# A change to a kernel

A Trainium2 kernel in raw Bass. Each change is traced through the code before it is run; then its result is given, and at the end why.

## The inputs

From the reference program:

~~~python
D_MODEL = 1024
BATCH = 1
SEQ = 512
DEPTH = 2
DEC_BATCH = 8
DEC_SEQ = 1
PAST_LEN = 1024
PAGE_SIZE = 128
DN_HEADS = 4
DN_DK = 128
DN_DV = 128
DN_CONV = 4
DN_CHUNK = 64
DA_HEADS = 4
DA_DH = 64
DA_DV = 2 * DA_DH
FFN_DIM = ((8 * D_MODEL // 3 + 127) // 128) * 128
PLE_DIM = 256
Q_BLOCK = 128
RMS_EPS = 1e-6
DN_QK = DN_HEADS * DN_DK
DN_V = DN_HEADS * DN_DV
DN_CONV_CH = 2 * DN_QK + DN_V
DA_QK = DA_HEADS * 2 * DA_DH
DA_V = DA_HEADS * DA_DV
IN_WIDTHS = (DN_CONV_CH, DN_V, DN_HEADS, DN_HEADS, DA_QK, DA_QK, DA_V, D_MODEL, D_MODEL)
D_IN = DN_CONV_CH + DN_V + 2 * DN_HEADS + 2 * DA_QK + DA_V + 2 * D_MODEL
kernel_name = "hybrid_deltanet_diffattn_macaron_step"
~~~

The reference program's inputs, by name, type and shape:

~~~text
x_prompt: float32 [1, 512, 1024]
x_sample: float32 [8, 1, 1024]
cache_k: float32 [2, 80, 128, 4, 128]
cache_v: float32 [2, 80, 128, 4, 128]
state_delta: float32 [2, 8, 4, 128, 128]
state_conv: float32 [2, 8, 3, 1536]
page_table: int32 [8, 8]
p_prompt: float32 [2, 1, 512, 256]
p_sample: float32 [2, 8, 1, 256]
norm_ffn1: float32 [2, 1024]
ffn1_w1: float32 [2, 1024, 2816]
ffn1_w3: float32 [2, 1024, 2816]
ffn1_w2: float32 [2, 2816, 1024]
norm_mix: float32 [2, 1024]
w_in: float32 [2, 1024, 5640]
dn_conv_w: float32 [2, 4, 1536]
dn_a_log: float32 [2, 4]
dn_dt_bias: float32 [2, 4]
dn_norm: float32 [2, 128]
da_lambda_q1: float32 [2, 64]
da_lambda_k1: float32 [2, 64]
da_lambda_q2: float32 [2, 64]
da_lambda_k2: float32 [2, 64]
da_norm: float32 [2, 128]
w_a: float32 [2, 512, 1024]
w_b: float32 [2, 512, 1024]
w_o: float32 [2, 1024, 1024]
norm_ffn2: float32 [2, 1024]
ffn2_w1: float32 [2, 1024, 2816]
ffn2_w3: float32 [2, 1024, 2816]
ffn2_w2: float32 [2, 2816, 1024]
norm_ple: float32 [2, 1024]
w_ple_gate: float32 [2, 1024, 1024]
w_ple: float32 [2, 256, 1024]
norm_final: float32 [1024]
~~~

## The kernel

This version passes the check below. Parts that the changes do not touch are left out, as marked.

~~~python
import math
from contextlib import ExitStack
import numpy as np
import concourse.bass as bass
from concourse import mybir
ALU = mybir.AluOpType
ACT = mybir.ActivationFunctionType
AXX = mybir.AxisListType.X
F32 = mybir.dt.float32
R32 = mybir.dt.float32r
I32 = mybir.dt.int32
P = 128
D = 1024
KD = D // P
SEQ = 512
NSEQ = 8
T = SEQ + NSEQ
HT = T // 2
DEPTH = 2
H = 4
# ... lines 21 to 35 left out
U_CONV, U_Z, U_Q, U_K, U_V, NU = 0, 12, 16, 20, 24, 28
SCALE = HD ** -0.5
NEG = -1.0e30
C_ID, C_ONE, C_SLOPE, C_LI, C_OML, C_EPS, NCC = 0, 128, 256, 260, 262, 264, 266
# ... lines 40 to 44 left out
LV = 6
# ... lines 46 to 49 left out
M_CMAT = M_BIAS + PAST
M_OWN = M_CMAT + NSEQ * H
# ... lines 52 to 55 left out
NCM = M_SM + 4
# ... lines 57 to 105 left out
        self.sem, self.steps, self.iters, self.bias, self.count = sem, steps, iters, bias, 0
    def at(self, step, layer, i=0):
        n = len(self.steps)
        return layer * (self.iters * n) + i * n + (self.bias + self.steps.index(step) + 1)
    def on(self, step, layer):
        self.count = self.count + 1
        assert self.at(step, layer) == self.bias + self.count, (step, layer, self.count)
        return self.sem
# ... lines 114 to 116 left out
def hybrid_trunk(nc, A, O):
    ctx = ExitStack()
    with ctx:
        base = [(nc.sbuf_base + 31) // 32 * 32]
        def at(name, shape, dt, offset):
            return nc.alloc_sbuf_tensor_at(name, shape, dt, offset=offset)
# ... lines 123 to 144 left out
        CC = sb("CC", [P, NCC])
# ... lines 146 to 152 left out
        pt_at = top.at
# ... lines 154 to 157 left out
        tb_at = top.at
        tb = sb("tb", [P, 2, T])
        PTh = at("PTh", [P, 2, T], R32, top.at - size([P, 2, T]))
        g_at = top.at
# ... lines 162 to 166 left out
        U = mix.sb("U", [P, NU, T])
        cm_at = mix.at
        CM = mix.sb("CM", [P, NCM])
# ... lines 170 to 182 left out
        dq = mix.sb("dq", [P, NSEQ, H, 2])
        dv, qk, bk = (mix.sb(n, [P, NSEQ, H]) for n in ("dv", "qk", "bk"))
        ucol, ocol = mix.sb("ucol", [P, 4, H]), mix.sb("ocol", [P, 4, H])
        qa = mix.sb("qa", [P, H, 32])
        ownx = mix.sb("ownx", [P, NSEQ])
        own, mxs, nms, eo, ls, cf = (mix.sb(n, [P, 1]) for n in ("own", "mxs", "nms", "eo", "ls", "cf"))
# ... lines 189 to 218 left out
        S, Sd, vn = hr.sb("S", [P, 2, H, P]), hr.sb("Sd", [P, H, P]), hr.sb("vn", [P, 2, 2 * P])
        assert hr.at <= raw_at
        aT = at("aT", [P, 4, SEQ], F32, pt_at)
        assert tmp_at + size([P, 2, T]) >= pt_at + 8192
        st = (st0, st1)
        Lx, Lb = (at(n, [P, SEQ], F32, tmp_at + 2048 * m) for m, n in enumerate(("Lx", "Lb")))
# ... lines 225 to 234 stand in the diff
        Mh = at("Mh", [P, KD, T], R32, g_at + 8 * T * 4)
        sg = at("sg", [P, 2, KD, T], F32, cm_at)
        Ml = at("Ml", [P, KD, T], R32, cm_at)
        assert cm_at + 2 * KD * T * 4 <= end
        z = Region(g_at)
# ... lines 240 to 242 left out
        pg = at("pg", [P, 2, 2, T], F32, g_at)
        pu = at("pu", [P, KD, T], F32, g_at + 4 * T * 4)
        yr = Region(g_at)
        yT = yr.sb("yT", [P, KD, T])
        ps = ctx.enter_context(nc.psum_tensor("ps", [P, 8, 512], F32))
        ident = CC[:, C_ID:C_ID + P]
        ones = CC[:, C_ONE:C_ONE + P]
        eps = CC[:, C_EPS:C_EPS + 1]
        def sem(name):
            return ctx.enter_context(nc.semaphore(name))
# ... lines 253 to 282 left out
        def track(name, steps, iters=1, bias=0):
            return Track(sem(name), steps.split(), iters, bias)
        levels = range(1, LV)
        loads, late_loads = sem("loads"), sem("late_loads")
        first_hi, first_lo = sem("first_hi"), sem("first_lo")
        x_load = [sem(f"x_load{n}") for n in range(4)]
        start_dve, start_act = sem("start_dve"), sem("start_act")
        y_ready = sem("y_ready")
# ... lines 291 to 297 stand in the diff
        t_dve = track("t_dve", "csam ba bt ax g kdx sexp sab")
        t_act = track("t_act", "csam w beta softplus decays asam")
        t_pool = track("t_pool", "w")
        l_act = track("l_act", "sq0 sq1 rt0 rt1", 4)
        l_pe = track("l_pe", "sum0 sum1", 4)
        l_dve = track("l_dve", "n0 n1", 4)
        def per(steps, *of):
# ... lines 305 to 311 stand in the diff
                      + " ".join(f"w{l}0 w{l}1 u{l}0 u{l}1" for l in levels) + " o0 o1 o2 o3")
        d_pool = track("d_pool", " ".join(f"m{l}0 m{l}1" for l in range(LV)))
# ... lines 314 to 320 stand in the diff
        NI = 4 * H
        def item(i):
            return f"{i // 4}{i % 4}"
        def stage(i, turned, tok, now, out):
            return ((f" {out}{(i - 6) // 4}" if i >= 6 and i % 4 == 2 else "") + (f" {turned}{item(i - 2)}" if i > 1 else "")
                    + (f" {tok}{i // 4}" if i < NI and i % 4 == 1 and i > 1 else "") + (f" {now}{item(i)}" if i < NI else ""))
        a_pe = track("a_pe", "vt0" + "".join(stage(i, "at", "vt", "score", "out") for i in range(NI + 2)) + " out3")
        a_dve = track("a_dve", " ".join((f"attn{item(i - 1)} " if i else "") + (f"max{item(i)}" if i < NI else "") for i in range(NI + 1)))
        a_act = track("a_act", "vt0" + "".join(stage(i, "at", "vt", "exp", "out") for i in range(NI + 2)) + " out3")
        n_act = track("n_act", " ".join(f"rt{k - 1} sq{k} yh{k - 1}" if k else "sq0" for k in range(8)) + " rt7 yh7")
# ... lines 331 to 339 left out
        def cache_pages(sp_, cache, L, t):
            s, half = (t % NSEQ, t // NSEQ) if t < 16 else ((t - 16) // 2, t % 2)
# ... lines 342 to 349 left out
        def _(sp_):
            def load(L, n, p, src, cols=2048):
                sp_.wait_ge(split_done, L * NB + (n + 1))
                half = cols // 2
                for a0 in (0, half):
                    sp_.dma_start(raw[:, p, a0:a0 + half], src[:, a0:a0 + half]).then_inc(raw_ready[p], 16)
            def dyn(w, L, i):
                return w[L, bass.ds(i, 1)].rearrange("o p c -> p (o c)")
            def ffn(L, nb, up, down, first=0):
# ... lines 359 to 361 left out
                with sp_.Fori(0, KD) as i:
                    for hf in range(2):
                        load(L, nb + KF + 2 * i + hf, hf, dyn(down, L, 2 * i + hf), cols=11 * P)
# ... lines 365 to 367 left out
            def state_load(L, b):
                sp_.dma_start(st[b][:, :, :], A["state_delta"][L, 4 * b:4 * b + 4].rearrange("s h k v -> k s h v")
                              ).then_inc(st_load[b], 16)
# ... lines 371 to 377 stand in the diff
            x_in(0)
            sp_.dma_start(par[:, :], A["par"][:, 0:G_LAM]).then_inc(loads, 16)
            for n in range(1, 4):
# ... lines 381 to 385 left out
            for L in range(DEPTH):
# ... lines 387 to 389 left out
                sp_.dma_start(CM[:, :], A["const_mix"]).then_inc(cm_load, 16)
# ... lines 391 to 395 left out
                sp_.dma_start(O["conv_tail"][L], rawtail[:, :, :]).then_inc(tail_out, 16)
                sp_.dma_start(O["conv_old"][L], scin[:, :, 8:24]).then_inc(tail_out, 16)
                seq(L, B_IN + 10, B_IN + 14)
                sp_.wait_ge(evac, L * NE + 42 + FREE)
                sp_.dma_start(O["kv"][L], U[:, U_K:U_K + 2 * H, :]).then_inc(kv_out, 16)
# ... lines 401 to 409 left out
                for t in range(2, 4):
                    cache_pages(sp_, A["cache_k"], L, t)
# ... lines 412 to 418 stand in the diff
                    cache_pages(sp_, A["cache_v"], L, t)
# ... lines 420 to 426 stand in the diff
                    sp_.dma_start(O["delta_prompt"][L, 0, b:H:2].rearrange("h k v -> k h v"), Sfin[:, 2 * b:2 * b + 2, :]
                                  ).then_inc(s_out, 16)
# ... lines 429 to 448 left out
                sp_.dma_start(O["y"][:, 2 * n:2 * n + 2, :], yT[:, 2 * n:2 * n + 2, :]).then_inc(outs, 16)
            sp_.wait_ge(outs, 64)
# ... lines 451 to 457 stand in the diff
            return x.unsqueeze(1).broadcast_to([P, H, P])
        def bank4(b):
# ... lines 460 to 480 left out
        def _(pe):
# ... lines 482 to 572 left out
            for L in range(DEPTH):
# ... lines 574 to 624 left out
                def decay(G):
                    pe.wait_ge(d_dve.sem, d_dve.at(f"z{G}", L))
                    if G:
                        pe.wait_ge(d_act.sem, d_act.at("l0", L))
                    else:
                        pe.wait_ge(l_act.sem, l_act.at("rt1", L, 3))
                    nc.tensor.matmul(ps[:, 4, :], CM[:, M_GT:M_GT + P], Zx[:, :], start=True, stop=True).then_inc(d_pe.on(f"e{G}", L), 1)
                def grams(G):
                    if G:
                        pe.wait_ge(d_dve.sem, d_dve.at("nt0", L))
# ... lines 635 to 642 left out
                    last.then_inc(d_pe.on(f"qk{G}", L), 1)
                def expand(G, b):
                    if G or b:
                        pe.wait_ge(d_act.sem, d_act.at("x00" if b and not G else f"x{G}0" if b else "x01", L))
# ... lines 647 to 651 left out
                def tokens(p):
# ... lines 653 to 655 left out
                    else:
                        pe.wait_ge(d_dve.sem, d_dve.at(f"kd{p - 2}", L))
                        pe.wait_ge(d_act.sem, d_act.at(f"vt{p - 2}", L))
# ... lines 659 to 670 left out
                def invert_first(G):
                    pe.wait_ge(d_pool.sem, d_pool.at(f"m0{G}", L))
                    if G:
                        pe.wait_ge(d_dve.sem, d_dve.at("kd3", L))
                        pe.wait_ge(d_act.sem, d_act.at("vt2", L))
                    else:
                        pe.wait_ge(d_act.sem, d_act.at("x11", L))
                        pe.wait_ge(d_dve.sem, d_dve.at("nt1", L))
# ... lines 679 to 683 left out
                    cells(TB[G], n0, lambda r, c: CM[r, M_I64:M_I64 + CH], False, False).then_inc(d_pe.on(f"t0{G}", L), 1)
                def invert_low(l, G):
                    pe.wait_ge(d_pool.sem, d_pool.at(f"m{l}{G}", L))
                    pe.wait_ge(d_dve.sem, d_dve.at(f"t{l - 1}{G}", L))
                    if l > 1:
                        pe.wait_ge(d_act.sem, d_act.at(f"w{l - 1}{G}", L))
                    cells(WB[G], NTl[:, G, l % 2, :], lambda r, c: Tm[r, G, c], True, True).then_inc(d_pe.on(f"w{l}{G}", L), 1)
                def invert(l, G):
                    pe.wait_ge(d_act.sem, d_act.at(f"w{l}{G}", L))
                    pe.wait_ge(d_act.sem, d_act.at(f"u{l - 1}{G}", L))
                    if l < LV - 1:
                        cells(TB[G], Ui[:, G, :], lambda r, c: W[r, G, c], False, l == LV - 2).then_inc(d_pe.on(f"t{l}{G}", L), 1)
                    cells(UB[G], W[:, G, :], lambda r, c: Ui[r, G, c], False, l == LV - 1).then_inc(d_pe.on(f"u{l}{G}", L), 1)
                def kcd(G):
                    pe.wait_ge(d_act.sem, d_act.at(f"u5{G}", L))
                    for x in range(4):
                        for h in range(H):
                            b = h % 2
# ... lines 702 to 722 stand in the diff
                    tr(ps[0:16, 3, 192:320], ucol[:, :, :].rearrange("p s h -> p (s h)")).then_inc(s_pe.on(f"t{b}", L), 1)
                def state_outer(b, s):
                    pe.wait_ge(s_dve.sem, s_dve.at(f"o{b}{s - 1}" if s else f"m{b}", L))
                    nc.tensor.matmul(ps[:, 3, :], bkm[:, s, :], Uz[:, :, :].rearrange("p h c -> p (h c)"), start=True, stop=True
# ... lines 727 to 740 stand in the diff
                                                start=s == 0, stop=s == NSEQ - 1)
                    last.then_inc(q_pe.on(f"k{t}", L), 1)
                def probs():
                    pe.wait_ge(q_dve.sem, q_dve.at("c", L))
                    pe.wait_ge(d_dve.sem, d_dve.at("kc0", L))
                    for g in range(NPAGE):
                        nc.tensor.matmul(ps[:, 7, 32 * g:32 * g + 32], Es[:, g * P:(g + 1) * P], Cm[:, :], start=True, stop=True)
                    nc.tensor.matmul(ps[:, 7, 256:288], ones, Co[:, :], start=True, stop=True).then_inc(q_pe.on("p", L), 1)
                def value(j):
                    s, half = j // 2, j % 2
                    cache_ready(pe, L, 16 + j)
                    if j == 0:
                        pe.wait_ge(q_dve.sem, q_dve.at("pz", L))
                        pe.wait_ge(s_dve.sem, s_dve.at("o13", L))
                    for g in range(4):
                        last = nc.tensor.matmul(ps[32 * g:32 * g + 32, 3, :], Pz[:, 4 * half + g, 32 * s:32 * s + 32], kb[j % 4][:, g, :],
                                                start=j == 0, stop=j == 15)
                    last.then_inc(q_pe.on(f"v{j}", L), 1)
                def sample_out():
# ... lines 760 to 763 left out
                    last.then_inc(q_pe.on("so", L), 1)
                def att_tok(h):
                    if h:
                        pe.wait_ge(a_act.sem, a_act.at(f"at{h - 1}3", L))
                    else:
                        pe.wait_ge(q_dve.sem, q_dve.at("max", L))
# ... lines 770 to 772 left out
                def att_scores(h, q):
# ... lines 774 to 776 left out
                    else:
                        pe.wait_ge(d_dve.sem, d_dve.at("kc0", L))
# ... lines 779 to 789 left out
                def att_out(h):
                    pe.wait_ge(a_act.sem, a_act.at(f"at{h}3", L))
                    if h:
                        pe.wait_ge(a_act.sem, a_act.at(f"out{h - 1}", L))
                    else:
                        pe.wait_ge(q_dve.sem, q_dve.at("pz", L))
                    for t in range(4):
                        last = nc.tensor.matmul(ps[:, 7, t * P:SEQ], vtok[:, h % 2, t * P:(t + 1) * P], aT[:, t, t * P:SEQ],
                                                start=t == 0, stop=t == 3)
                    last.then_inc(a_pe.on(f"out{h}", L), 1)
                def scan_new(n):
                    G, x = n // 4, n % 4
                    if n:
                        pe.wait_ge(d_dve.sem, d_dve.at(f"s{n - 1}", L))
                    else:
                        pe.wait_ge(d_dve.sem, d_dve.at("kc1", L))
                        pe.wait_ge(d_act.sem, d_act.at("u51", L))
# ... lines 807 to 815 left out
                    last.then_inc(d_pe.on(f"vn{n}", L), 1)
                def scan_state(n):
                    pe.wait_ge(d_dve.sem, d_dve.at(f"vn{n}", L))
                    if n % 2 == 0 and n:
                        pe.wait_ge(d_act.sem, d_act.at(f"o{n // 2 - 1}", L))
# ... lines 821 to 824 left out
                    last.then_inc(d_pe.on(f"ds{n}", L), 1)
# ... lines 826 to 845 left out
                decay(1)
                grams(1)
                expand(1, 0)
# ... lines 849 to 886 stand in the diff
                        att_out((i - 6) // 4)
                    if i > 1:
                        att_tr(*divmod(i - 2, 4))
                    if i < NI:
# ... lines 891 to 894 left out
                    if i > 1 and i % 2 == 0 and i <= NI:
                        scan_out(i // 2 - 1)
                    if i < NI:
                        if i > 1 and i % 4 == 1:
                            att_tok(i // 4)
# ... lines 900 to 910 stand in the diff
                pe.wait_ge(d_act.sem, d_act.at("o3", L))
                def head_sum(k):
# ... lines 913 to 917 left out
                    for c in range(2):
                        last = nc.tensor.matmul(ps[:, 4 + 2 * (k % 2) + c, 0:HT], ones, tb[:, k % 2, c * HT:(c + 1) * HT],
                                                start=True, stop=True)
                    last.then_inc(n_pe.on(f"sum{k}", L), 1)
                def gate_mid(j):
                    head_sum(j)
                    if j == 0:
                        pe.wait_ge(q_dve.sem, q_dve.at("o", L))
# ... lines 926 to 978 left out
        def _(act):
            def A_(out, in_, func, **kw):
                return nc.scalar.activation(out, in_, func, **kw)
            def hi(L, n, p, i_half, cols=2048):
                act.wait_ge(block_done, L * NB + n + 1)
                act.wait_ge(raw_ready[p], L * (NB // 2 * 32) + i_half * 32 + 32)
                A_(whi[:, p, 0:cols], raw[:, p, 0:cols], ACT.Copy).then_inc(hi_done, 1)
# ... lines 986 to 1034 left out
            for L in range(DEPTH):
# ... lines 1036 to 1044 left out
                A_(U[:, 0:NCONV, SEQ:T], csam[:, :, :], ACT.Silu).then_inc(t_act.on("csam", L), 1)
                act.wait_ge(ba_load, L * 16 + 16)
                A_(wbah[:, :, :], wba[:, :, :], ACT.Copy).then_inc(t_act.on("w", L), 1)
                def l2_squares(i):
                    for p in range(2):
                        if i:
                            act.wait_ge(l_pe.sem, l_pe.at(f"sum{p}", L, i - 1))
                        A_(tb[:, p, :], U[:, i + 4 * p, :], ACT.Square).then_inc(l_act.sem, 1)
# ... lines 1053 to 1089 left out
                def decay(G):
                    act.wait_ge(d_pe.sem, d_pe.at(f"e{G}", L))
                    if G:
                        act.wait_ge(d_dve.sem, d_dve.at("nt0", L))
                    else:
                        act.wait_ge(l_dve.sem, l_dve.at("n1", L, 3))
                    A_(Lx[:, :], ps[:, 4, :], ACT.Exp).then_inc(d_act.on(f"l{G}", L), 1)
                def expand(G, b):
                    act.wait_ge(d_pe.sem, d_pe.at(f"x{G}{b}", L))
                    if G or b:
                        act.wait_ge(d_dve.sem, d_dve.at("qd00" if b and not G else f"qd{G}0" if b else "qd01", L))
                    A_(Eb[:, :], ps[:, 7, :], ACT.Exp).then_inc(d_act.on(f"x{G}{b}", L), 1)
                def values(p):
                    act.wait_ge(d_pe.sem, d_pe.at(f"vt{p}", L))
                    A_(Vt[:, p, :], ps[:, 1 + 2 * (p % 2), :], ACT.Copy).then_inc(d_act.on(f"vt{p}", L), 1)
                def first(G):
                    act.wait_ge(d_pe.sem, d_pe.at(f"u0{G}", L))
                    A_(Ui[:, G, :], ps[:, UB[G], :], ACT.Copy).then_inc(d_act.on(f"u0{G}", L), 1)
                def level_w(l, G):
                    act.wait_ge(d_pe.sem, d_pe.at(f"w{l}{G}", L))
                    A_(W[:, G, :], ps[:, WB[G], :], ACT.Copy).then_inc(d_act.on(f"w{l}{G}", L), 1)
                def level_u(l, G):
                    act.wait_ge(d_pe.sem, d_pe.at(f"u{l}{G}", L))
                    A_(Ui[:, G, :], ps[:, UB[G], :], ACT.Copy).then_inc(d_act.on(f"u{l}{G}", L), 1)
# ... lines 1114 to 1129 left out
                def att_out(h):
                    act.wait_ge(a_pe.sem, a_pe.at(f"out{h}", L))
                    A_(U[:, U_Q + h, 0:SEQ], ps[:, 7, :], ACT.Copy).then_inc(a_act.on(f"out{h}", L), 1)
                def scan_out(p):
                    act.wait_ge(d_pe.sem, d_pe.at(f"o{p}", L))
                    A_(U[:, 8:12, p * P:(p + 1) * P].rearrange("p (a r) c -> p r a c", r=2),
                       ps[:, 1:3, 256:512].rearrange("p r (a c) -> p r a c", a=2), ACT.Copy).then_inc(d_act.on(f"o{p}", L), 1)
# ... lines 1137 to 1155 left out
                act.wait_ge(q_dve.sem, q_dve.at("max", L))
                A_(Es[:, :], Es[:, :], ACT.Exp, scale=SCALE, bias=nms[:, 0:1], accum_out=ls[:, 0:1])
                A_(eo[:, :], own[:, :], ACT.Exp, scale=SCALE, bias=nms[:, 0:1]).then_inc(q_act.on("exp", L), 1)
                act.wait_ge(q_pe.sem, q_pe.at("k15", L))
                att_tok(0)
                act.wait_ge(d_pe.sem, d_pe.at("kc1", L))
                for i in range(NI + 2):
# ... lines 1163 to 1174 left out
                    elif i == NI:
                        for m in range(3, 6):
                            normal(m)
                    else:
                        normal(6)
# ... lines 1180 to 1188 stand in the diff
                    if k > 1:
                        act.wait_ge(n_pe.sem, n_pe.at(f"sum{k - 2}", L))
                    if k == 4:
                        act.wait_ge(q_dve.sem, q_dve.at("o", L))
                    A_(tb[:, k % 2, :], U[:, 8 + k if k < 4 else U_Q + k - 4, :], ACT.Square).then_inc(n_act.on(f"sq{k}", L), 1)
                    if k < 4:
                        A_(U[:, U_Z + k, :], U[:, U_Z + k, :], ACT.Silu)
# ... lines 1196 to 1200 left out
                def head_high(k):
                    act.wait_ge(n_dve.sem, n_dve.at(f"y{k}", L))
                    A_(Yh[:, k, :], U[:, 8 + k if k < 4 else U_Q + k - 4, :], ACT.Copy).then_inc(n_act.on(f"yh{k}", L), 1)
# ... lines 1204 to 1240 left out
        def _(pool):
# ... lines 1242 to 1260 left out
            for L in range(DEPTH):
                ffn(L, 0, 0)
                blocks(L, 24, 7, cols=11 * P)
                blocks(L, 38, 4)
# ... lines 1265 to 1270 stand in the diff
                        if l > 1:
                            pool.wait_ge(d_pe.sem, d_pe.at(f"w{l - 2}{G}" if l > 2 else f"t0{G}", L))
                    else:
                        pool.wait_ge(d_dve.sem, d_dve.at(f"nt{G}", L))
                    nc.gpsimd.tensor_tensor(flat(NTl[:, G, l % 2, :]), flat(NT[:, G, :]), rows(M_ML + CH * l), ALU.mult
                                            ).then_inc(d_pool.on(f"m{l}{G}", L), 1)
                def decay(b):
                    pool.wait_ge(s_pe.sem, s_pe.at(f"r{b}", L))
                    x = st[b][:, :, :].rearrange("p s (h c) -> p (s h) c", h=H)
# ... lines 1280 to 1288 stand in the diff
                decay(0)
                for l in range(2, LV):
                    for G in range(2):
                        mask(l, G)
                    if l == 3:
                        decay(1)
                pool.wait_ge(d_pe.sem, d_pe.at("w51", L))
                nc.gpsimd.memset(Pz[:, :, :], 0.0).then_inc(q_pool.on("pz", L), 1)
                pool.wait_ge(q_pe.sem, q_pe.at("v13", L))
                lo(L, B_GATE, 0)
                pool.wait_ge(q_pe.sem, q_pe.at("v15", L))
                for n in range(B_GATE + 1, B_UP2 + 2):
                    lo(L, n, n % 2)
                ffn(L, B_UP2, 1)
                blocks(L, B_UP2 + KF + 2, 7, cols=11 * P)
                blocks(L, B_PLE, 1, cols=1024)
                blocks(L, B_PLE + 2, 3 if L + 1 < DEPTH else 2)
        @block.vector
        def _(dve):
            V = nc.vector
            def TT(out, a_, b_, op):
                return V.tensor_tensor(out, a_, b_, op)
# ... lines 1311 to 1371 left out
            for L in range(DEPTH):
# ... lines 1373 to 1395 left out
                def low_u(i):
                    u = U_Q + 2 * i if i < 6 else U_Z + 2 * (i - 6)
                    for m in range(2):
# ... lines 1399 to 1402 left out
                        TT(halves(U[:, u + m, :]), pair(2 * m), halves(R[:, :]), ALU.mult).then_inc(evac if m else half_evac, 1)
# ... lines 1404 to 1471 left out
                def spread(G):
# ... lines 1473 to 1475 left out
                    TT(z, inner(g), rows(M_UPC), ALU.mult).then_inc(d_dve.on(f"z{G}", L), 1)
                def decays(G):
                    dve.wait_ge(d_act.sem, d_act.at(f"l{G}", L))
                    TT(flat(Lx[:, :]), flat(Lx[:, :]), rows(M_INC), ALU.mult)
                    dve.drain()
                    TT(flat(Lb[:, :]), flat(Lx[:, :]), inner(negb[:, 2 * G:2 * G + 2, :]), ALU.mult).then_inc(d_dve.on(f"lb{G}", L), 1)
                    dve.wait_ge(d_pe.sem, d_pe.at(f"qk{G}", L))
                    gram = ps[:, 5:7, :].rearrange("p y (z a c) -> p (y z) a c", a=2, c=CH)
                    TT(flat(attnT[:, G, :]), flat(Lx[:, :]), gram[:, :, 0], ALU.mult).then_inc(d_dve.on(f"at{G}", L), 1)
                    dve.drain()
                    TT(flat(NT[:, G, :]), flat(Lb[:, :]), gram[:, :, 1], ALU.mult).then_inc(d_dve.on(f"nt{G}", L), 1)
                def queries(G, b):
                    dve.wait_ge(d_act.sem, d_act.at(f"x{G}{b}", L))
                    q = U[:, b:4:2, 256 * G:256 * (G + 1)].rearrange("p a (x c) -> p a x c", x=4)
                    TT(q, q, grid(Eb[:, :]), ALU.mult).then_inc(d_dve.on(f"qd{G}{b}", L), 1)
                def keys(p):
                    dve.wait_ge(d_pe.sem, d_pe.at(f"kt{p}", L))
                    k = bank4(2 * (p % 2))
                    TT(Ke[:, p, :].rearrange("p (h c) -> p h c", h=H), k, col4(egn[:, p, :]), ALU.mult).then_inc(d_dve.on(f"ke{p}", L), 1)
                    TT(Kd[:, p, :].rearrange("p (h c) -> p h c", h=H), k, col4(ekd[:, p, :]), ALU.mult).then_inc(d_dve.on(f"kd{p}", L), 1)
                def level(l, G):
                    dve.wait_ge(d_pe.sem, d_pe.at(f"t{l}{G}", L))
                    V.tensor_copy(Tm[:, G, :], ps[:, TB[G], :]).then_inc(d_dve.on(f"t{l}{G}", L), 1)
                def kcd(G):
                    dve.wait_ge(d_pe.sem, d_pe.at(f"kc{G}", L))
                    for b in range(2):
                        last = V.tensor_copy(U[:, 4 + b:8:2, 256 * G:256 * (G + 1)].rearrange("p a (x c) -> p a x c", x=4),
                                             grid(ps[:, (TB, WB)[b][G], :]))
                    last.then_inc(d_dve.on(f"kc{G}", L), 1)
                def state_new(b):
                    dve.wait_ge(s_pe.sem, s_pe.at(f"r{b}", L))
# ... lines 1507 to 1513 left out
                    TT(ucol[:, :, :], dv[:, 4 * b:4 * b + 4, :], ucol[:, :, :], ALU.subtract).then_inc(s_dve.on(f"u{b}", L), 1)
# ... lines 1515 to 1518 left out
                def state_rows(b):
                    dve.wait_ge(s_pe.sem, s_pe.at(f"t{b}", L))
                    TT(bkm[:, :, :], ps[0:16, 3, 64:192].unsqueeze(1).broadcast_to([16, 4, P]), col4(CM[0:16, M_SM:M_SM + 4]), ALU.mult)
                    TT(Uz[:, :, :], ps[0:16, 3, 192:320].unsqueeze(1).broadcast_to([16, H, P]), col4(CM[0:16, M_HM:M_HM + H]), ALU.mult
                       ).then_inc(s_dve.on(f"m{b}", L), 1)
                def state_add(b, s):
                    if s == 0:
                        dve.wait_ge(s_pool.sem, s_pool.at(f"a{b}", L))
                    dve.wait_ge(s_pe.sem, s_pe.at(f"o{b}{s}", L))
                    TT(st[b][:, s, :], st[b][:, s, :], ps[:, 3, :], ALU.add).then_inc(s_dve.on(f"o{b}{s}", L), 1)
                def query_mask():
                    dve.wait_ge(q_pool.sem, q_pool.at("qz", L))
                    v = qz[:, :].rearrange("p (s c) -> p s c", c=129)
                    for m in range(2):
                        r = slice(HD * m, HD * (m + 1))
                        V.tensor_copy(v[r, :, NSEQ * m:NSEQ * m + 97:32], U[r, U_Q:U_Q + H, SEQ:T].rearrange("p h s -> p s h"))
# ... lines 1535 to 1542 stand in the diff
                    dve.wait_ge(q_pe.sem, q_pe.at(f"k{8 * half + 7}", L))
                    last = TT(Es[:, half * SEQ:(half + 1) * SEQ], CM[:, M_BIAS + half * SEQ:M_BIAS + (half + 1) * SEQ], ps[:, 6, :], ALU.add)
                    if half == 0:
                        last.then_inc(q_dve.on("k0", L), 1)
                        return
                    dve.drain()
                    V.reduce_max(mxs[:, :], Es[:, :], AXX)
                    dve.drain()
                    TT(mxs[:, :], mxs[:, :], own[:, :], ALU.max)
                    dve.drain()
                    V.tensor_scalar(nms[:, :], mxs[:, :], -SCALE, None, ALU.mult).then_inc(q_dve.on("max", L), 1)
                def coefs():
                    dve.wait_ge(q_act.sem, q_act.at("exp", L))
                    TT(ls[:, :], ls[:, :], eo[:, :], ALU.add)
                    V.scalar_tensor_tensor(out=cf[:, :], in0=CM[:, M_MAP + 1:M_MAP + 2], scalar=nlam[:, 0:1],
                                           in1=CM[:, M_MAP:M_MAP + 1], op0=ALU.mult, op1=ALU.add)
                    dve.drain()
                    V.reciprocal(ls[:, :], ls[:, :])
                    dve.drain()
                    TT(cf[:, :], cf[:, :], ls[:, :], ALU.mult)
                    dve.drain()
                    V.tensor_scalar(Cm[:, :], CM[:, M_CMAT:M_CMAT + NSEQ * H], cf[:, 0:1], None, ALU.mult)
                    dve.drain()
                    V.tensor_scalar(Co[:, :], Cm[:, :], eo[:, 0:1], None, ALU.mult).then_inc(q_dve.on("c", L), 1)
                def prob_mask():
                    dve.wait_ge(q_pe.sem, q_pe.at("p", L))
                    dve.wait_ge(q_pool.sem, q_pool.at("pz", L))
                    v = Pz[:, :, :].rearrange("p g (s c) -> p g s c", c=36)
                    V.tensor_copy(v[:, :, :, 0:H], ps[:, 7, 0:256].rearrange("p (g s h) -> p g s h", g=NPAGE, s=NSEQ))
                    V.tensor_copy(po[:, :, :].rearrange("p s h -> p (s h)"), ps[:, 7, 256:288]).then_inc(q_dve.on("pz", L), 1)
# ... lines 1573 to 1597 left out
                def scan_new(n):
                    dve.wait_ge(d_pe.sem, d_pe.at(f"vn{n}", L))
                    b = beta[:, n // 2, 2 * (n % 2):2 * (n % 2) + 2]
                    TT(vn[:, n % 2, :].rearrange("p (a c) -> p a c", a=2), ps[:, 0, 0:256].rearrange("p (a c) -> p a c", a=2), col4(b), ALU.mult
                       ).then_inc(d_dve.on(f"vn{n}", L), 1)
                def scan_state(n):
                    dve.wait_ge(d_pe.sem, d_pe.at(f"ds{n}", L))
                    ds = ps[:, 1:3, 0:256].rearrange("p r (a c) -> p r a c", a=2)
# ... lines 1606 to 1611 left out
                    last.then_inc(d_dve.on(f"s{n}", L), 1)
                    if n < 7:
                        dve.drain()
                        TT(sd, new, dl[:, :, n + 1, :].unsqueeze(3).broadcast_to([P, 2, 2, P]), ALU.mult).then_inc(d_dve.on(f"sd{n}", L), 1)
# ... lines 1616 to 1618 left out
                V.tensor_copy(dq[:, :, :, 1], U[:, 0:4, SEQ:T].rearrange("p h s -> p s h"))
                V.tensor_copy(dq[:, :, :, 0], U[:, 4:8, SEQ:T].rearrange("p h s -> p s h"))
                V.tensor_copy(dv[:, :, :], U[:, 8:12, SEQ:T].rearrange("p h s -> p s h"))
# ... lines 1622 to 1627 stand in the diff
                low_u(7)
                spread(1)
                queries(0, 1)
                for p in range(2):
                    keys(p)
                decays(1)
                queries(1, 0)
# ... lines 1635 to 1650 stand in the diff
                        level(l, 0)
                    if l == 1:
# ... lines 1653 to 1674 stand in the diff
                        if i % 2:
                            scan_state(i // 2)
                        else:
                            scan_new(i // 2)
                    if i:
# ... lines 1680 to 1688 stand in the diff
                    if m == 3:
                        dve.wait_ge(d_pe.sem, d_pe.at("o3", L))
                    V.scalar_tensor_tensor(out=Hl[:, m, :], in0=X[:, m, :], scalar=gain(L, 1, m), in1=Hh[:, m, :].bitcast(F32),
                                           op0=ALU.mult, op1=ALU.subtract).then_inc(hl_done, 1)
                dve.wait_ge(q_pe.sem, q_pe.at("so", L))
                TT(aq[:, :, :], U[:, U_V:U_V + 4, SEQ:T], po[:, :, :].rearrange("p s h -> p h s"), ALU.mult)
                dve.drain()
                TT(U[:, U_Q:U_Q + 4, SEQ:T], aq[:, :, :], ps[:, 3, 0:32].rearrange("p (h s) -> p h s", h=H), ALU.add
                   ).then_inc(q_dve.on("o", L), 1)
# ... lines 1698 to 1704 stand in the diff
                    else:
                        dve.wait_ge(half_done, L * 16 + (9 + j))
                    TT(halves(sg[:, j % 2, 2 * (j // 2) + m, :]), pair(2 * m), halves(R[:, :]), ALU.mult
                       ).then_inc(evac if m else half_evac, 1)
                def head_norm(k):
                    y = U[:, 8 + k if k < 4 else U_Q + k - 4, :]
# ... lines 1711 to 1867 left out
~~~

## The check

Each version is built for the chip and then run in the instruction-level simulator with its race detector on. The run must end, and the outputs must be finite and agree with the reference within bounds. A version can fail by a data race, a semaphore race, a deadlock, NaN or inf, wrong values, a read of memory that it has not written, or a refusal by the build. The simulator fills memory that was never written with NaN and refuses most reads of bytes that still belong to an earlier tile. The race detector takes semaphore waits and drains, with what follows from them, as order. Queue order serves between TensorE's matmuls and transposes, except in the row-tile case below; on another engine it does not order a compute instruction's write after an earlier compute instruction's read, whatever the distance. It also counts as data races, when nothing orders them, two engines on one PSUM bank and 32-partition quadrant, reads included; two matmuls from different row tiles of one tiling mode into one bank and quadrant; and two Pool instructions in which different Q7 cores both read or both write the same 16 partitions, the cores being counted from each operand's start partition. A wait on an engine's compute instruction covers its earlier compute instructions. Most reads of SBUF or PSUM bytes last written under another tensor's name are refused, padding included.

## Change 1, to the kernel above

~~~diff
--- before.py
+++ after.py
@@ -225,10 +225,10 @@
         Zx, Eb = (at(n, [P, SEQ], F32, tb_at + 2048 * m) for m, n in enumerate(("Zx", "Eb")))
         Es = at("Es", [P, PAST], F32, tmp_at)
         Osb = at("Osb", [P, SEQ], F32, scr_at + 13312)
-        qz = at("qz", [P, NSEQ * 129], F32, tb_at)
+        qz = at("qz", [P, NSEQ * 129], F32, pt_at)
         vtok = at("vtok", [P, 2, SEQ], F32, tb_at)
-        bkm = at("bkm", [16, 4, P], F32, pt_at)
-        Uz = at("Uz", [16, H, P], F32, pt_at + 2048)
+        bkm = at("bkm", [16, 4, P], F32, tb_at)
+        Uz = at("Uz", [16, H, P], F32, tb_at + 2048)
         kb = [at(f"kb{n}", [P, 4, SEQ], F32, o) for n, o in enumerate((whi_at, wlo_at, whi_at + 8192, wlo_at + 8192))]
         Yh = at("Yh", [P, KD, T], R32, g_at)
         Yl = at("Yl", [P, KD, T], R32, g_at + U_K * T * 4)
@@ -291,7 +291,8 @@
         cv_ready = sem("cv_ready")
         cv_done = sem("cv_done")
         cm_load, ba_load, sc_load = sem("cm_load"), sem("ba_load"), sem("sc_load")
-        tail_out, s_out, kv_out, st_out = (sem(n) for n in ("tail_out", "s_out", "kv_out", "st_out"))
+        tail_out, s_out, kv_out = (sem(n) for n in ("tail_out", "s_out", "kv_out"))
+        st_out = [sem("st_out0"), sem("st_out1")]
         st_load, p_load = [sem("st_load0"), sem("st_load1")], sem("p_load")
         k_load = [sem(f"k_load{n}") for n in range(4)]
         t_pe = track("t_pe", "ba tok gcum sab")
@@ -305,7 +306,7 @@
             return " ".join(f"{n}{g}" for g in of for n in steps.split())
         lv = " ".join(f"w{l}0 w{l}1 t{l}0 u{l}0 t{l}1 u{l}1" for l in levels[:-1])
         d_pe = track("d_pe", "e0 qk0 x00 x01 kt0 vt0 kt1 vt1 e1 qk1 x10 x11 kt2 vt2 kt3 vt3 u00 t00 u01 t01 "
-                     + lv + " w50 w51 u50 kc0 u51 kc1 vn0 ds0 " + " ".join(f"vn{n}" + (f" o{n // 2 - 1}" if n % 2 == 0 else "") + f" ds{n}" for n in range(1, 8)) + " o3")
+                     + lv + " w50 w51 u50 u51 kc0 kc1 vn0 ds0 " + " ".join(f"vn{n}" + (f" o{n // 2 - 1}" if n % 2 == 0 else "") + f" ds{n}" for n in range(1, 8)) + " o3")
         d_dve = track("d_dve", "z0 lb0 at0 nt0 qd00 z1 qd01 ke0 kd0 ke1 kd1 lb1 at1 nt1 qd10 qd11 ke2 kd2 ke3 kd3 t00 t01 "
                       + " ".join(f"t{l}0 t{l}1" for l in levels[:-1]) + " kc0 kc1 " + " ".join(f"vn{n} s{n} sd{n}" for n in range(7)) + " vn7 s7")
         d_act = track("d_act", "l0 x00 x01 vt0 vt1 l1 x10 x11 vt2 vt3 u00 u01 "
@@ -314,7 +315,7 @@
         s_pe = track("s_pe", " ".join(f"r{b} t{b} o{b}0 o{b}1 o{b}2 o{b}3" for b in range(2)))
         s_dve = track("s_dve", "cols " + " ".join(f"u{b} m{b} o{b}0 o{b}1 o{b}2 o{b}3" for b in range(2)))
         s_pool = track("s_pool", "a0 a1")
-        q_pe = track("q_pe", "own " + " ".join(f"k{j}" for j in range(16)) + " p " + " ".join(f"v{j}" for j in range(16)) + " so")
+        q_pe = track("q_pe", " ".join(f"k{j}" for j in range(3)) + " own k3 " + " ".join(f"k{j}" for j in range(4, 16)) + " p " + " ".join(f"v{j}" for j in range(16)) + " so")
         q_dve = track("q_dve", "qz own k0 max c pz o")
         q_act = track("q_act", "exp os")
         q_pool = track("q_pool", "qz pz")
@@ -371,7 +372,7 @@
             def state_store(L, b):
                 sp_.wait_ge(s_dve.sem, s_dve.at(f"o{b}3", L))
                 sp_.dma_start(O["delta_sample"][L, 4 * b:4 * b + 4].rearrange("s h k v -> k s h v"), st[b][:, :, :]
-                              ).then_inc(st_out, 16)
+                              ).then_inc(st_out[b], 16)
             def x_in(n):
                 sp_.dma_start(X[:, 2 * n:2 * n + 2, :], A["x"][:, 2 * n:2 * n + 2, :]).then_inc(x_load[n], 16)
             load(0, 0, 0, A["ffn1_up"][0, 0])
@@ -412,7 +413,7 @@
                 for t in range(4, 16):
                     sp_.wait_ge(q_pe.sem, q_pe.at(f"k{t - 4}", L))
                     cache_pages(sp_, A["cache_k"], L, t)
-                    if t == 12:
+                    if t == 15:
                         state_store(L, 0)
                 for t in range(16, 32):
                     sp_.wait_ge(q_pe.sem, q_pe.at(f"k{t - 4}" if t < 20 else f"v{t - 20}", L))
@@ -420,7 +421,8 @@
                     if t == 19:
                         state_store(L, 1)
                     if t == 23:
-                        sp_.wait_ge(st_out, L * 32 + 32)
+                        for b in range(2):
+                            sp_.wait_ge(st_out[b], L * 16 + 16)
                         load(L, B_GATE, 0, A["w_gate"][L, 0])
                 sp_.wait_ge(d_dve.sem, d_dve.at("s7", L))
                 for b in range(2):
@@ -451,7 +453,8 @@
             sp_.wait_ge(tail_out, DEPTH * 32)
             sp_.wait_ge(s_out, DEPTH * 32)
             sp_.wait_ge(kv_out, DEPTH * 16)
-            sp_.wait_ge(st_out, DEPTH * 32)
+            for b in range(2):
+                sp_.wait_ge(st_out[b], DEPTH * 16)
         def eq(x):
             return x.unsqueeze(2).broadcast_to([x.shape[0], x.shape[1], P])
         def heads(x):
@@ -702,21 +705,22 @@
                             last = nc.tensor.matmul(ps[:, (TB, WB)[b][G], cell(x, h)], Ke[part(b), 2 * G + x // 2, wide(x % 2, h)],
                                                     Ui[part(b), G, cell(x, h)], start=True, stop=True)
                     last.then_inc(d_pe.on(f"kc{G}", L), 1)
-                def state_read(b):
-                    pe.wait_ge(st_load[b], L * 16 + 16)
-                    if b:
-                        pe.wait_ge(s_dve.sem, s_dve.at("o03", L))
-                    else:
-                        pe.wait_ge(s_dve.sem, s_dve.at("cols", L))
-                        pe.wait_ge(d_act.sem, d_act.at("vt3", L))
-                    for s in range(4):
-                        for h in range(H):
-                            o = 2 * (s * H + h)
-                            last = nc.tensor.matmul(ps[:, 3, o:o + 2], st[b][:, s, h * P:(h + 1) * P], dq[:, 4 * b + s, h, :],
-                                                    start=True, stop=True)
-                    if b == 0:
-                        last = nc.tensor.matmul(ps[:, 3, 32:64], ones, qk[:, :, :].rearrange("p s h -> p (s h)"), start=True, stop=True)
-                    last.then_inc(s_pe.on(f"r{b}", L), 1)
+                def state_read(b, s):
+                    if s == 0:
+                        pe.wait_ge(st_load[b], L * 16 + 16)
+                        if b:
+                            pe.wait_ge(s_dve.sem, s_dve.at("o03", L))
+                        else:
+                            pe.wait_ge(s_dve.sem, s_dve.at("cols", L))
+                            pe.wait_ge(d_act.sem, d_act.at("vt3", L))
+                    for h in range(H):
+                        o = 2 * (s * H + h)
+                        last = nc.tensor.matmul(ps[:, 3, o:o + 2], st[b][:, s, h * P:(h + 1) * P], dq[:, 4 * b + s, h, :],
+                                                start=True, stop=True)
+                    if s == 3:
+                        if b == 0:
+                            last = nc.tensor.matmul(ps[:, 3, 32:64], ones, qk[:, :, :].rearrange("p s h -> p (s h)"), start=True, stop=True)
+                        last.then_inc(s_pe.on(f"r{b}", L), 1)
                 def state_turn(b):
                     pe.wait_ge(s_dve.sem, s_dve.at(f"u{b}", L))
                     tr(ps[0:16, 3, 64:192], bk[:, 4 * b:4 * b + 4, :].rearrange("p s h -> p (s h)"))
@@ -727,14 +731,18 @@
                                      ).then_inc(s_pe.on(f"o{b}{s}", L), 1)
                 def own_score():
                     pe.wait_ge(q_dve.sem, q_dve.at("qz", L))
+                    pe.wait_ge(d_act.sem, d_act.at("vt3", L))
                     for h in range(H):
-                        last = nc.tensor.matmul(ps[32 * h:32 * h + 32, 6, 0:NSEQ], qa[:, h, :], U[:, U_K + h, SEQ:T], start=True, stop=True)
+                        last = nc.tensor.matmul(ps[32 * h:32 * h + 32, 3, 320:320 + NSEQ], qa[:, h, :], U[:, U_K + h, SEQ:T], start=True, stop=True)
                     last.then_inc(q_pe.on("own", L), 1)
                 def key(t):
                     s, half = t % NSEQ, t // NSEQ
                     cache_ready(pe, L, t)
-                    if s == 0:
-                        pe.wait_ge(q_dve.sem, q_dve.at("k0" if half else "own", L))
+                    if s == 0 and half:
+                        pe.wait_ge(q_dve.sem, q_dve.at("k0", L))
+                    elif s == 0:
+                        pe.wait_ge(q_dve.sem, q_dve.at("qz", L))
+                        pe.wait_ge(d_dve.sem, d_dve.at("nt1", L))
                     for h in range(H):
                         last = nc.tensor.matmul(ps[32 * h:32 * h + 32, 6, :].rearrange("p (g k) -> p g k", g=4),
                                                 qz[:, s * P + 32 * h:s * P + 32 * h + 32], kb[t % 4][:, :, h * P:(h + 1) * P],
@@ -849,38 +857,49 @@
                 expand(1, 1)
                 tokens(2)
                 tokens(3)
+                key(0)
+                state_read(0, 0)
                 invert_first(0)
-                state_read(0)
+                state_read(0, 1)
+                key(1)
+                state_read(0, 2)
+                key(2)
+                own_score()
+                state_read(0, 3)
+                key(3)
                 invert_first(1)
-                own_score()
                 for l in levels:
-                    b = l // 4
+                    if l == 4:
+                        state_read(1, 1)
                     invert_low(l, 0)
-                    key(3 * l - 3)
+                    if l < LV - 1:
+                        key(3 * l + 1)
+                    else:
+                        state_outer(1, 0)
+                    if l == 4:
+                        state_read(1, 2)
                     invert_low(l, 1)
                     if l == 1:
                         state_turn(0)
+                    elif l < 4:
+                        state_outer(0, (1, 3)[l - 2])
                     elif l == 4:
-                        state_turn(1)
-                    else:
-                        state_outer(b, (1, 3)[l - 2] if l < 4 else 1)
-                    key(3 * l - 2)
+                        state_read(1, 3)
+                    key(3 * l + 2 if l < LV - 1 else 15)
                     invert(l, 0)
-                    key(3 * l - 1)
-                    if l == LV - 1:
-                        kcd(0)
-                    if l in (1, 4):
-                        state_outer(b, 0)
+                    if l < 4:
+                        key(3 * l + 3)
+                    if l == 1:
+                        state_outer(0, 0)
                     elif l == 2:
                         state_outer(0, 2)
                     elif l == 3:
-                        state_read(1)
-                    else:
-                        state_outer(1, 2)
+                        state_read(1, 0)
+                    elif l == 4:
+                        state_turn(1)
                     invert(l, 1)
-                key(15)
+                kcd(0)
                 kcd(1)
-                state_outer(1, 3)
                 att_tok(0)
                 for i in range(NI + 2):
                     if i >= 6 and i % 4 == 2:
@@ -900,11 +919,12 @@
                         att_scores(*divmod(i, 4))
                     if i == 1:
                         probs()
-                    if 4 <= i < NI:
-                        value(i - 4)
-                    elif i >= NI:
-                        value(2 * i - 20)
-                        value(2 * i - 19)
+                    if i < 3:
+                        state_outer(1, i + 1)
+                    else:
+                        value(i - 3)
+                    if i == NI + 1:
+                        value(15)
                 att_out(H - 1)
                 sample_out()
                 pe.wait_ge(d_dve.sem, d_dve.at("s7", L))
@@ -1180,9 +1200,9 @@
                         normal(7)
                         act.wait_ge(q_pe.sem, q_pe.at("v12", L))
                         hi(L, B_GATE, 0, 26)
-                att_out(H - 1)
                 act.wait_ge(q_pe.sem, q_pe.at("v15", L))
                 A_(Osb[:, :], ps[:, 3, :], ACT.Copy).then_inc(q_act.on("os", L), 1)
+                att_out(H - 1)
                 hi(L, B_GATE + 1, 1, 26)
                 act.wait_ge(s_dve.sem, s_dve.at("o13", L))
                 def head_square(k):
@@ -1265,6 +1285,8 @@
                 pool.wait_ge(t_act.sem, t_act.at("w", L))
                 nc.gpsimd.tensor_tensor(wbal[:, :, :], wba[:, :, :], wbah[:, :, :].bitcast(F32), ALU.subtract
                                         ).then_inc(t_pool.sem, 1)
+                nc.gpsimd.memset(qz[:, :], 0.0)
+                nc.gpsimd.memset(qa[:, :, :], 0.0).then_inc(q_pool.on("qz", L), 1)
                 blocks(L, 46, 3)
                 def mask(l, G):
                     if l:
@@ -1280,9 +1302,6 @@
                     nc.gpsimd.tensor_tensor(x, x, col4(sab[:, 0, 4 * b:4 * b + 4, :].rearrange("p s h -> p (s h)"))
                                             .broadcast_to([P, 4 * H, P]), ALU.mult).then_inc(s_pool.on(f"a{b}", L), 1)
                 mask(0, 0)
-                pool.wait_ge(d_dve.sem, d_dve.at("qd11", L))
-                nc.gpsimd.memset(qz[:, :], 0.0)
-                nc.gpsimd.memset(qa[:, :, :], 0.0).then_inc(q_pool.on("qz", L), 1)
                 mask(0, 1)
                 mask(1, 0)
                 mask(1, 1)
@@ -1535,8 +1554,8 @@
                         last = V.tensor_copy(qa[r, :, NSEQ * m:NSEQ * (m + 1)], U[r, U_Q:U_Q + H, SEQ:T])
                     last.then_inc(q_dve.on("qz", L), 1)
                 def own_sum():
-                    dve.wait_ge(q_pe.sem, q_pe.at("own", L))
-                    TT(ownx[:, :], CM[:, M_OWN:M_OWN + NSEQ], ps[:, 6, 0:NSEQ], ALU.mult)
+                    dve.wait_ge(s_pe.sem, s_pe.at("r0", L))
+                    TT(ownx[:, :], CM[:, M_OWN:M_OWN + NSEQ], ps[:, 3, 320:320 + NSEQ], ALU.mult)
                     dve.drain()
                     V.reduce_sum(own[:, :], ownx[:, :], AXX).then_inc(q_dve.on("own", L), 1)
                 def scores(half):
@@ -1622,6 +1641,7 @@
                 dve.drain()
                 TT(bk[:, :, :], dq[:, :, :, 0], sab[:, 1, :, :], ALU.mult)
                 TT(qk[:, :, :], dq[:, :, :, 0], dq[:, :, :, 1], ALU.mult).then_inc(s_dve.on("cols", L), 1)
+                query_mask()
                 low_u(6)
                 decays(0)
                 queries(0, 0)
@@ -1635,16 +1655,17 @@
                 queries(1, 1)
                 for p in range(2, 4):
                     keys(p)
-                query_mask()
                 level(0, 0)
+                level(0, 1)
                 own_sum()
-                level(0, 1)
                 state_new(0)
                 for l in levels:
                     if l == 2:
                         state_add(0, 0)
+                        scores(0)
                     elif l == 3:
                         state_add(0, 2)
+                        state_add(0, 3)
                     elif l == 4:
                         state_new(1)
                     if l < LV - 1:
@@ -1653,22 +1674,16 @@
                         state_rows(0)
                     elif l == 2:
                         state_add(0, 1)
-                    elif l == 3:
-                        state_add(0, 3)
-                        scores(0)
                     elif l == 4:
                         state_rows(1)
-                    else:
-                        state_add(1, 0)
-                        state_add(1, 1)
-                        kcd(0)
                     if l < LV - 1:
                         level(l, 1)
-                state_add(1, 2)
+                state_add(1, 0)
                 scores(1)
+                kcd(0)
                 kcd(1)
-                state_add(1, 3)
-                dve.wait_ge(st_out, L * 32 + 16)
+                coefs()
+                dve.wait_ge(st_out[0], L * 16 + 16)
                 dve.wait_ge(d_pe.sem, d_pe.at("u51", L))
                 for i in range(NI + 1):
                     if i < NI:
@@ -1680,9 +1695,9 @@
                         att_probs(*divmod(i - 1, 4))
                     if i < NI:
                         att_max(*divmod(i, 4))
-                    if i == 0:
-                        coefs()
-                    elif i == 2:
+                    if i < 3:
+                        state_add(1, i + 1)
+                    if i == 1:
                         prob_mask()
                 for m in range(KD):
                     dve.wait_ge(hg_done, L * KD + m + 1)
@@ -1698,7 +1713,7 @@
                 dve.wait_ge(kv_out, L * 16 + 16)
                 dve.wait_ge(tail_out, L * 32 + 32)
                 dve.wait_ge(s_out, L * 32 + 32)
-                dve.wait_ge(st_out, L * 32 + 32)
+                dve.wait_ge(st_out[1], L * 16 + 16)
                 def gate_half(j, m):
                     if m:
                         done(L, B_GATE + j)
~~~

### Trace

1. The hunks, in order.
- Layout: `qz` moves from `tb_at` to `pt_at`. `bkm` and `Uz` move from `pt_at`, `pt_at + 2048` to `tb_at`, `tb_at + 2048`. `vtok` stays at `tb_at`.
- `st_out` becomes two semaphores.
- `d_pe` order: `u50 u51 kc0 kc1`.
- `q_pe` order: `k0 k1 k2 own k3 ...`.
- SP: `state_store` increments `st_out[b]`. Store 0 moves from t 12 to t 15, and the waits are split.
- PE: `state_read(b, s)` is cut in four. `own_score` goes to bank 3, columns 320:328. `key` waits for `qz` and `nt1`.
- PE schedule: keys shift, `kcd(0)` goes after the levels, and `state_outer(1, 1..3)` moves into the attention loop. `value(i - 3)` replaces the old indices.
- ACT: the `Osb` copy comes before the last `att_out`.
- Pool: the `qz`, `qa` memsets move earlier, without the `qd11` wait.
- DVE: `own_sum` reads bank 3 after `r0`. `query_mask`, `scores`, `state_add`, `kcd` and `coefs` move.

2. Track counts. PE runs key(0), key(1), key(2), own, key(3), matching `q_pe`. Level 1 runs keys 4, 5, 6; level 3 runs 10, 11, 12; level 4 runs 13, 14; level 5 runs 15. `d_pe` ends the levels with u50, u51, then kc0, kc1, as issued. `s_dve` goes u0 m0 o00 o01 o02 o03 u1 m1 o10, then o11, o12, o13 at i = 0, 1, 2, in track order. The counts close.

3. Store semaphores. Each b increments by 16 per layer; the waits are `L * 16 + 16` and finally `DEPTH * 16`. Two stores no longer share a count, so no foreign increment can satisfy a wait.

4. `qz` at `pt_at`. It takes 8 * 129 * 4 = 4128 bytes. The line `assert tmp_at + size([P, 2, T]) >= pt_at + 8192` with a size of 4160 puts `tmp_at` at `pt_at + 4032` or more. Could `qz` reach `Lx` at `tmp_at`? The assert alone leaves 96 bytes open; the lines defining `tmp_at` are left out. `aT` shares `pt_at`, but it follows the keys: `scores(1)` waits k15, the last reader of `qz`. The earlier users of `pt_at` before the moved memset are also in left-out lines. `qz` is set by Pool, then DVE writes it after `q_pool` qz, and PE waits `q_dve` qz.

5. `own_score` in bank 3. It waits vt3, and PE already waited vt3 before `state_read(0, 0)`. Its `start=True` clears bits in bank 3, where only completed single-matmul groups stand. The Trainium skill's PSUM page says the clearing touches bits and not data, so nothing is lost. `own_sum` waits r0, issued after own; the next PE writes of bank 3 in `state_turn(0)` wait u0, which DVE signals after `own_sum`. This closes.

6. Deadlock over state steps. DVE at level 2 waits o00, from PE level 1, then k7, from PE level 2 after `invert_low(2, 0)`, whose t10 is already given. key(8) needs k0, given by `scores(0)`. At level 3 DVE waits o02 (PE level 2) and o03 (PE level 3, before `invert(3, 0)`). `state_outer(0, 3)` needs o02, which DVE gives first. `state_read(1, 0)` needs o03 and follows. The chain advances.

7. `bkm`, `Uz` at `tb_at` against the older `Zx` and `Eb`. The last reader of `Zx` is PE x11, long before t0, which `state_rows(0)` waits for. DVE's own last read of `Eb` is qd11; PE waits kd3 in `invert_first(1)` before `state_turn(0)`, so the t0 wait orders that too. This closes.

8. `bkm`, `Uz` against `vtok`, which has the same base. `vtok` is [P, 2, 512] fp32: half 0 is `tb_at` to +2048, half 1 is +2048 to +4096. `bkm` is [16, 4, 128] fp32 over partitions 0..15: exactly the bytes of half 0. `Uz` is the bytes of half 1. Does the last read of `bkm` precede the first write of `vtok`?
PE now issues `kcd(1)`, `att_tok(0)`, then the loop. With `if i < 3: state_outer(1, i + 1)`, reads of `bkm[:, 1, :]`, `bkm[:, 2, :]`, `bkm[:, 3, :]` come at i = 0, 1, 2. Those are bytes 512..2047 of the region. Before the change, `state_outer(1, 3)` stood in front of `att_tok(0)`.

9. When is `vtok` half 0 written? `a_act` begins `vt0 exp00`, and ACT runs `wait k15`, `att_tok(0)`, `wait kc1`, then the loop. The body of ACT's `att_tok` is left out, but `att_out(0)` reads `vtok[:, 0, t * P:(t + 1) * P]` for t 0..3, so all 512 columns are filled by that step. PE's vt0 increment precedes every moved `state_outer`, so a wait on it gives no order over these reads. k15 and kc1 are earlier still.

10. Could a hidden wait on s_dve o13 in ACT's `att_tok(0)` order it? At i = 2 PE does `att_tr(0, 0)` before `state_outer(1, 3)`. The transpose needs the probabilities of item 00, which need ACT's exp00, and `a_act` puts that after vt0. Such a wait would therefore close a cycle. Without it, the vt0 copy is certainly done before `state_outer(1, 3)` reads `bkm[:, 3, :]`: that matmul finds `vtok` data there, on every schedule.

11. For `state_outer(1, 1)` at i = 0 nothing orders the two sides. PE waits o10, which DVE gave before `scores(1)`, and kc0 in `att_scores(0, 0)`. ACT, released by `q_dve` max, does the `Es` exp, `eo` and then the vt0 copy. Both arrive shortly after `max`. PE reads `bkm[:, 1, :]` while ACT writes the same bytes in partitions 0..15, with no semaphore between them. This is the earliest meeting, one step ahead of the certain stale read at i = 2. The same holds for `state_outer(1, 2)` at i = 1.

12. Remaining places. `Uz` meets `vtok` half 1 only at vt1, PE i = 5, after the outers. `value(0)` at i = 3 waits pz and o13, which DVE gives at i = 1 and i = 2. The values run 0..14 for i = 3..17, then 15. The `Osb` copy waits v15, and `sample_out` follows. These close.

13. Weighing. One fault stands: `state_outer(1, 1..3)` was moved past the first `vtok` write while `bkm` was moved onto `vtok`'s bytes. It begins as an unordered pair, ACT's write of `vtok` half 0 against PE's read of `bkm[:, 1, :]`. The stale read of foreign bytes comes with the later steps and is the second candidate. The forecast is a failure by data race in layer 0, with a refused read of another tensor's bytes as the alternative.

Verdict before the run: it fails with a data race (chance of passing: 4 in 100).

### Result

The version deadlocked.

~~~text
DeadlockException: Deadlock detected!
simulate(): machine quiescent with 24 timeline(s) still parked — deadlock:
  core 0 I-1273: parked on SemWait { wait: SyncWait { sync_type: semaphore, id: 171, ant_name: Some("q_pe"), wait_mode: sem_ge_imm, wait_value: Some(15), wait_reg: None }, receive_overhead_ns: 0 }
  core 0 I-17417: parked on SemWait { wait: SyncWait { sync_type: semaphore, id: 164, ant_name: Some("d_pe"), wait_mode: sem_ge_imm, wait_value: Some(39), wait_reg: None }, receive_overhead_ns: 8 }
  core 0 I-18926: parked on SemWait { wait: SyncWait { sync_type: semaphore, id: 168, ant_name: Some("s_pe"), wait_mode: sem_ge_imm, wait_value: Some(7), wait_reg: None }, receive_overhead_ns: 35 }
[cut]
~~~

## Trying a fix

The message, cut after three waits, has q_pe 15 (k13, SP's wait at t 17), d_pe 39 (w40) and s_pe 7 (r1). PE is in `invert_low(4, 0)`, which waits for m40. Pool runs `decay(1)` after the level-3 masks, and that waits for r1. The new `state_read(1, 3)` gives r1 only after `invert_low(4, 1)`, so PE and Pool wait for each other. Splitting `state_read` set this off; step 6 left Pool out. Pool must issue m40 and m41 first, so `decay(1)` moves to level 4, still ahead of its reader `state_add(1, 0)`. The race of steps 8 to 11 would show next: outers 1 to 3 must precede `att_tok(0)`, and the adds that they await must leave DVE's attention loop.

~~~diff
--- before.py
+++ after.py
@@ -901,4 +901,6 @@
                 kcd(0)
                 kcd(1)
+                for s in range(1, 4):
+                    state_outer(1, s)
                 att_tok(0)
                 for i in range(NI + 2):
@@ -920,7 +922,5 @@
                     if i == 1:
                         probs()
-                    if i < 3:
-                        state_outer(1, i + 1)
-                    else:
+                    if i > 2:
                         value(i - 3)
                     if i == NI + 1:
@@ -1310,5 +1310,5 @@
                     for G in range(2):
                         mask(l, G)
-                    if l == 3:
+                    if l == 4:
                         decay(1)
                 pool.wait_ge(d_pe.sem, d_pe.at("w51", L))
@@ -1683,4 +1683,6 @@
                 kcd(0)
                 kcd(1)
+                for s in range(1, 4):
+                    state_add(1, s)
                 coefs()
                 dve.wait_ge(st_out[0], L * 16 + 16)
@@ -1696,6 +1698,4 @@
                     if i < NI:
                         att_max(*divmod(i, 4))
-                    if i < 3:
-                        state_add(1, i + 1)
                     if i == 1:
                         prob_mask()
~~~

Pool gives m40 and m41 before it waits for r1, and m50 and m51 follow without a cycle. The wait for vt0 then covers every read of `bkm` and `Uz` before `vtok` is written. DVE gives o10 to o13 after kc0 and kc1, which PE has already issued, so tracks and waits close. What remains is a hidden fault in left-out lines, likely an earlier user of `pt_at` or of the bytes of `Osb`. A pass is more likely than not. Chance of passing: 77 in 100.

The patched version passed the check.

The run confirms that no deadlock or reported race remains; the patched version was not run on a chip. The patch cures both faults, though no run tested a hunk alone. It gives up overlapping outers and adds 1 to 3 with attention. That order is needed only while `bkm` lies on the bytes of `vtok` half 0; whether other bytes are free for it is not printed. "DVE gives o10 to o13 after kc0 and kc1" is false of o10: `state_add(1, 0)` precedes `kcd(0)`.

## Why change 1 failed

An engine stops at an unmet wait and issues nothing behind it. The message shows waits for k13, w40 and r1; that PE itself stands at the wait for m40 is read from the code, since the message is cut. Before the change, `state_read(1)` stood whole at level 3, ahead of PE's waits for the level 4 masks. The Trainium skill's page on debugging hangs lists an unsatisfiable set of waits as a cause, so a chip would stall too (not run).

The trace in hindsight. Step 6 went wrong. It traced DVE and PE through level 3, ended with "The chain advances", and never entered level 4 or Pool's queue, so it took Pool's masks as given. Pool's `if l == 3:` with `decay(1)`, set beside PE's `elif l == 4:` with `state_read(1, 3)`, would have shown the cycle. Step 2 counted the tracks correctly, but matching counts cannot show a cycle between engines.

Steps 8 to 11 found a second fault, the reads of `bkm` by `state_outer(1, 1)` to `state_outer(1, 3)` against ACT's write of `vtok` half 0. The printed code supports it, though the body of ACT's `att_tok` is left out, but the run stopped at level 4, so no run showed it. Step 11 puts the first of these reads "one step ahead" of the stale read at i = 2; it is at i = 0, two iterations ahead. The patched version keeps the shared bytes and puts those reads before `att_tok(0)`. Step 13's "One fault stands" is false, and its forecast of a data race is wrong because of the deadlock that step 6 missed.

To carry over. When a change moves an increment to a later place in its engine's queue, as a split can do, list every engine that waits for its increment, and check what each of those queues holds behind that wait that the producer needs first.
